# A change to a kernel

A Trainium2 kernel in raw Bass. Each change is traced through the code before it is run; then its result is given, and at the end why.

## The inputs

From the reference program:

~~~python
D_MODEL = 1024
BATCH = 1
SEQ = 512
DEPTH = 2
GRID_W = 64
N_MEM = 256
HEAD_DIM = 64
N_BRANCH = 4
BRANCH_WIDTH = D_MODEL // N_BRANCH
IN_WIDTH = 9 * BRANCH_WIDTH
RET_HEADS = BRANCH_WIDTH // HEAD_DIM
RET_CHUNK = 128
ROPE_THETA = 10000.0
POOL_WINDOWS = (2, 4, 8, 16)
POOL_GROUPS = len(POOL_WINDOWS)
POOL_GROUP_DIM = BRANCH_WIDTH // POOL_GROUPS
NA_HEADS = BRANCH_WIDTH // HEAD_DIM
NA_WIN_ROWS = 8
NA_WIN_COLS = 16
NA_QBLOCK_COLS = 16
NA_KBLOCK_COLS = 2 * NA_QBLOCK_COLS
MEM_HEADS = BRANCH_WIDTH // HEAD_DIM
FF_HIDDEN = -(-8 * D_MODEL // (3 * 256)) * 256
NEG_INF = -1e30
EPS = 1e-6
MEM_LEN = 256
NORM_EPS = 1e-6
BLOCK = 128
SWA_HEADS = 8
SWA_KV_HEADS = 2
SWA_WINDOW = 128
MLA_HEADS = 8
MLA_Q_RANK = 384
MLA_KV_RANK = 256
MLA_NOPE_DIM = 64
MLA_ROPE_DIM = 32
MLA_V_DIM = 64
A_Q = SWA_HEADS * HEAD_DIM
A_KV = SWA_KV_HEADS * HEAD_DIM
EVEN_IN = A_Q + 2 * A_KV + MLA_Q_RANK + MLA_KV_RANK + MLA_ROPE_DIM
DIL_HEADS = D_MODEL // HEAD_DIM
X_HEADS = 4
def setup_inputs(seed=0):
    out = dict(first_inputs(seed))
    for name, value in second_inputs(seed + 1).items():
        if name != "x":
            out[name + "_2"] = value
    return out
def setup_inputs(seed=0):
    import zlib
    import numpy as np
    out = dict(_drawn_inputs(seed))
    spreads = {}
    factors = {'norm_mem_g': 8.0,
     'ret_norm_g': 6.57,
     'pool_scale': 4.115,
     'na_q_norm_g': 8.0,
     'na_k_norm_g': 8.0,
     'na_rpb': 8.0,
     'mem_q_norm_g': 8.0,
     'mem_k_norm_g': 8.0,
     'norm_ffn_g': 2.91,
     'l0_mix_norm_2': 8.0,
     'l0_sinks_2': 64.0,
     'l0_q_norm_2': 8.0,
     'l0_kv_norm_2': 8.0,
     'l0_x_norm_2': 8.0,
     'l0_mem_norm_2': 8.0,
     'l0_ffn_norm_2': 8.0,
     'l1_mix_norm_2': 8.0,
     'l1_x_norm_2': 8.0,
     'l1_mem_norm_2': 8.0,
     'l1_ffn_norm_2': 25.116,
     'final_norm_2': 7.848}
    for name, (base, spread) in spreads.items():
        noise = np.random.default_rng([zlib.crc32(name.encode()), seed]).standard_normal(out[name].shape)
        drawn = base * np.exp(spread * noise) if base else spread * noise
        out[name] = __import__('jax').numpy.asarray(drawn.astype(out[name].dtype))
    for name, factor in factors.items():
        out[name] = (out[name] * factor).astype(out[name].dtype)
    return out
~~~

## The kernel

This version passes the check below. Parts that the changes do not touch are left out, as marked.

~~~python
from contextlib import ExitStack, contextmanager
import numpy as np
import concourse.bass as bass
from concourse import mybir
F32 = mybir.dt.float32
F32R = mybir.dt.float32r
I32 = mybir.dt.int32
ACT = mybir.ActivationFunctionType
ALU = mybir.AluOpType
AX_X = mybir.AxisListType.X
P = 128
D = 1024
S = 512
MEM = 256
HD = 64
KT = D // P
ST = S // P
MT = MEM // P
# ... lines 19 to 29 left out
RW, RA, RD = 4, 4, 2
# ... lines 31 to 33 left out
    at = 0
# ... lines 35 to 47 left out
def chunk_counts():
    ffn = sum(2 * g + KT for g in GROUPS)
    block1 = 24 + 5 * KT + KT + ffn
    even = 20 + KT + 16 + ffn
# ... lines 52 to 64 stand in the diff
class Counts:
    def __init__(self):
        self.n = {}
# ... lines 68 to 70 left out
    def take(self, name):
        i = self.n.get(name, 0)
        self.n[name] = i + 1
        return i
    def at(self, name, i):
        return i + 1 + CREDIT.get(name, 0) + self.loop.get(SAME.get(name, name), 0)
    def last(self, name):
        return self.at(name, self.n.get(name, 0) - 1)
# ... lines 79 to 83 left out
    def repeat(self, eng, times, per):
        first = dict(self.n)
# ... lines 86 to 100 left out
class Signalled:
    def __init__(self, ins, order):
        self.ins, self.order = ins, order
    def then_inc(self, sem, by):
        self.ins.then_inc(sem, by)
        self.order.last, self.order.item = sem, None
        self.order.count(sem)
    def release(self, pa_done, i):
        self.ins.then_inc(pa_done[i % RA], 1)
        self.order.last, self.order.item = pa_done[i % RA], i
class InOrder:
    def __init__(self, eng, counts, nc):
        self.eng, self.counts, self.last, self.item = eng, counts, None, None
        self.vector, self.scalar = nc.vector, nc.scalar
    def count(self, sem):
        given = self.counts.given
        given[sem.name] = given.get(sem.name, 0) + 1
# ... lines 118 to 120 left out
    def wait(self):
        if self.last and self.item is not None:
            self.eng.wait_ge(self.last, self.counts.bank(self.item)[1])
        elif self.last:
            c, name = self.counts, self.last.name
            self.eng.wait_ge(self.last, c.given[name] + CREDIT.get(name, 0) + c.loop.get(SAME.get(name, name), 0))
# ... lines 127 to 153 left out
class Phase:
    def __init__(self, kind, pairs, out, params=None, layer=0):
        self.kind, self.pairs, self.out, self.params, self.layer = kind, pairs, out, params or {}, layer
# ... lines 157 to 177 left out
        return p if self.kind in ("mem", "cross") else p % 2
    def key_tiles(self, i):
        if self.kind in ("dil", "mla"):
# ... lines 181 to 184 left out
    def values(self, vbuf, p, j, kt):
# ... lines 186 to 197 left out
        return vbuf[:, a:a + HD]
    def prepare(self, p):
        return [(self, p, what) for what in self.pieces()]
    def pieces(self):
        return {"dil": ("Cq", "Rq", "Ck", "Rk", "Cv", "Tv"), "cross": ()}[self.kind]
# ... lines 203 to 218 stand in the diff
        [(na, 1, "Nk"), (RET, 0, "Cq")],
        [(RET, 0, "Rq"), (RET, 0, "Ck")],
        [(RET, 0, "Rk"), (RET, 0, "Cg"), (RET, 0, "X")],
        [(RET, 1, "D")],
        [(RET, 1, "X"), (RET, 1, "Cq")],
        [(RET, 1, "Rq"), (RET, 1, "Ck")],
        [(RET, 1, "Rk"), (na, 1, "Cv")],
# ... lines 226 to 234 left out
def second(swa, mla):
    beside = [
        [(LAT, 4, "L")],
        [(swa, 1, "Cq")],
        [(swa, 1, "Rq"), (LAT, 0, "L"), (LAT, 0, "Vs")],
        [(LAT, 0, "V"), (LAT, 1, "L")],
        [(LAT, 2, "L"), (LAT, 0, "NV")],
        [(swa, 2, "Cq"), (LAT, 0, "Qs")],
        [(swa, 2, "Rq"), (swa, 3, "Cq"), (LAT, 0, "Q")],
# ... lines 244 to 271 stand in the diff
    tiles = [(ph, p, a) for ph in phases for p in range(ph.pairs) for a in range(len(ph.tiles))]
    for s in range(0, len(tiles) + 4, 2):
        if s < len(tiles):
            for what in "SN":
                for one in (s, s + 1):
                    yield (what, *tiles[one])
        for one in beside[s // 2]:
            yield ("piece", *one)
        for what, behind in (("T", 2), ("O", 4)):
# ... lines 281 to 291 left out
def schedule(ph, after=()):
# ... lines 293 to 306 left out
        for what, behind in (("T", 2), ("O", 4)):
# ... lines 308 to 310 left out
def build(nc, dram):
    ctx = ExitStack()
    with ctx:
        def sb(name, shape, dt=F32):
            return ctx.enter_context(nc.sbuf_tensor(name, shape, dt))
        def sem(name):
            return ctx.enter_context(nc.semaphore(name))
# ... lines 318 to 323 left out
        w_hi, w_lo = sb("w_hi", [P, RW, 1024], F32R), sb("w_lo", [P, RW, 1024], F32R)
# ... lines 325 to 336 left out
        vbuf = sb("vbuf", [P, 2048])
        work = sb("work", [P, 8, S])
        sm, pr, pt, sg = work[:, 0:4], work[:, 0:5], work[:, 5:7], work[:, 4:8]
        tabs = sb("tabs", [P, S])
        rope = sb("rope", [P, 4, S])
        mats = sb("mats", [P, 5, P])
        ident, blockones, ones, swap64, swap96 = (mats[:, k] for k in range(5))
        par = sb("par", [P, NCOL])
# ... lines 345 to 350 stand in the diff
        acc = qs[:, 1]
        band, band_keys, band_values = mrg[:, 5, 0:2 * P], mrg[:, 6], mrg[:, 7]
        latent_root = (qbuf[:, 3], vbuf[:, S:2 * S])
        mem_sq = b_all[:, KT + 4:KT + 8].rearrange("p a n -> p (a n)").rearrange("p (k n) -> p k n", n=MEM)
        mem_temps = (kbuf[:, 3, 0:MEM], kbuf[:, 3, MEM:2 * MEM])
        mem2_raw = vbuf[:, :].rearrange("p (k n) -> p k n", n=MEM)
        mem2_hl = tuple(m_hi[:, 4 * k:4 * k + 4].rearrange("p a n -> p (a n)").rearrange("p (k n) -> p k n", n=MEM)
# ... lines 358 to 361 left out
        early_values = mrg[:, 2:4].rearrange("p a n -> p (a n)")
        mem2_flat = mrg[:, 4:8].rearrange("p a n -> p (a n)")
        rooted_turns = sq
        rm_early, early_temps = mrg[:, 5, MEM:2 * MEM], (mrg[:, 4, 0:MEM], mrg[:, 4, MEM:2 * MEM])
# ... lines 366 to 368 left out
        turned = work[:, 7]
# ... lines 370 to 380 left out
        pa = [ctx.enter_context(nc.psum_tensor(f"pa{i}", [P, S], F32)) for i in range(RA)]
# ... lines 382 to 385 left out
        turn = sem("pool_turn")
        wsplit = sem("wsplit")
        cdone = sem("cdone")
# ... lines 389 to 393 left out
        pa_full = sem("pa_full")
        pa_done = [sem(f"pa_done{b}") for b in range(RA)]
# ... lines 396 to 417 left out
        rm_full = sem("rm_full")
# ... lines 419 to 432 left out
        def wait_read(eng, n, i):
            b, count = n.bank(i)
            eng.wait_ge(pa_done[b], count)
# ... lines 436 to 438 left out
        def _(sp):
            sp.dma_start(par[:], dram["par"]).then_inc(const_in, 16)
            def load(at, row):
                if at >= RR:
                    sp.wait_ge(wsplit, at - RR + 1)
                sp.dma_start(raw[:, at % RR], dram["w"][row]).then_inc(loaded[at % RR], 16)
            def load_halves(at, row, half):
# ... lines 446 to 451 stand in the diff
                    first += 1
                if last % RR:
                    straight(first, last - 1, ahead)
                    return load(last - 1, last - 1 + ahead)
                with sp.Fori(first // RR, last // RR) as i:
                    for j in range(RR):
                        sp.wait_ge(wsplit, (i - 1) * RR + j + 1)
                        sp.dma_start(raw[:, j], dram["w"][bass.ds(i * RR + j + ahead, 1)].rearrange("a p n -> (a p) n"))\
                          .then_inc(loaded[j], 16)
            load(0, FRONT[0])
            for k in range(KT):
                if k == KT // 2:
                    load(1, FRONT[1])
                sp.dma_start(x[:, k], dram["x"][:, k]).then_inc(x_in[k], 16)
            sp.dma_start(mraw, dram["mem"]).then_inc(aux_in[6], 16)
            sp.dma_start(mats[:], dram["mats"]).then_inc(mats_in, 16)
            n_front = len(FRONT)
            missing = 24 + 5 * KT - n_front
            for l in range(2):
# ... lines 471 to 487 stand in the diff
                pool.wait_ge(loaded[j % RR], (i * (RW // RR) + j // RR + 1) * 16)
                if not first:
                    pool.wait_ge(cdone, (i - 1) * RW + j + 1)
                pool.sem_inc(turn, 1)
                for at in (0, 512):
                    half = slice(at, at + 512)
                    ins = nc.gpsimd.tensor_scalar(w_hi[:, j, half], raw[:, j % RR, half], 1.0, 1.0, ALU.mult, ALU.mult)
# ... lines 495 to 511 left out
        def _(pe):
            n = Counts()
            mm = nc.tensor.matmul
            def next_chunk():
                c = n.take("cdone")
                if c:
                    pe.wait_ge(wsplit, n.at("wsplit", c))
                return c % RW
# ... lines 520 to 522 left out
            def bank_a():
                i = n.take("pa_done")
                wait_read(pe, n, i - RA)
                return pa[i % RA]
# ... lines 527 to 530 left out
            def products(out, weights, acts, first=True, last=True, hold=None, waits=None):
                k_n = len(weights)
                for k in range(k_n):
                    if waits:
                        waits(k)
# ... lines 536 to 545 left out
            H = (h_hi, h_lo)
            B = (b_hi, b_lo)
            MN = (mn_hi, mn_lo)
            EARLY = (mne_hi, mne_lo)
            def act_tile(src, k, cols=slice(None)):
                return src[0][:, k, cols], src[1][:, k, cols]
            def linear(bank, src=H, k_n=KT, k_0=0, width=S, slot=None, w_0=0, hold=None, waits=None):
                s = next_chunk() if slot is None else slot
                split, n.late_split = n.late_split, None
                inside, n.inside = n.inside, []
# ... lines 556 to 562 stand in the diff
                    if starts:
                        wait_first_chunk(k)
                    if split:
                        pe.wait_ge(split_full, split - (k_n - 1 - k))
                    elif own:
                        own(k)
                ins = products(bank[:, 0:width], [w_tile(s, w_0 + k) for k in range(k_n)],
                               [act_tile(src, k_0 + k) for k in range(k_n)], hold=hold, waits=waits)
                assert not inside
                if split and not starts:
# ... lines 573 to 578 stand in the diff
                    i = n.take("sq_used")
                    pe.wait_ge(sq_full, n.at("sq_full", i))
                    mm(bank[:, 0:width], mat, sq[:, i % 2, 0:width], start=(k == 0), stop=(k == k_n - 1))\
# ... lines 582 to 587 left out
            def stream_norm(final=False):
# ... lines 589 to 593 left out
                def sum_up():
# ... lines 595 to 597 left out
                    mm(bank[:, :], ones, pair2[:, last % 2], start=False, stop=True).then_inc(acc_used, 1)
# ... lines 599 to 602 left out
            def rot(mat):
# ... lines 604 to 606 left out
                n.take("pd_full")
                mm(bank[:, :], mat, qs[:, i], start=True, stop=True).then_inc(pd_full, 1)
                return n.take("qk_full")
# ... lines 610 to 616 stand in the diff
                n.qs_item[n.qs_n % 2] = n.n["pa_done"] - 1
                n.qs_n += 1
            def piece(ph, p, what):
                if what in ("Cq", "Ck"):
                    linear(bank_a()).then_inc(cdone, 1)
                    if ph.kind == "cross":
# ... lines 623 to 642 stand in the diff
                    linear(bank_a()).then_inc(cdone, 1)
                elif what == "Cv":
                    linear(bank_a()).then_inc(cdone, 1)
# ... lines 646 to 665 stand in the diff
                elif what == "Rr":
                    n.inside.append(lambda: rot(swap96))
                elif what in ("Qs", "Vs"):
                    pass
                elif what in ("Q", "V"):
                    k_n = 3 if what == "Q" else 2
                    bank = bank_a()
# ... lines 673 to 676 left out
                    ins.then_inc(pa_full, 1)
# ... lines 678 to 684 left out
                elif what == "U":
# ... lines 686 to 690 left out
                    for i in (2 * p, 2 * p + 1):
# ... lines 692 to 697 left out
                        if i < ST - 1:
                            n.take("pa_full")
                            ins.then_inc(pa_full, 1)
# ... lines 701 to 722 left out
                elif what == "Tv":
                    wait_read(pe, n, n.vt_item)
                    for first, last in ((0, 4), (4, 7)) if ph.kind == "na" else ((0, 4),):
                        bank = bank_a()
                        wide = HD if ph.kind == "na" else P
# ... lines 728 to 731 left out
                        ins.then_inc(pa_full, 1)
                elif what in ("Cg", "L"):
                    linear(bank_a()).then_inc(cdone, 1)
                elif what == "Cm":
                    s = next_chunk()
                    if p == 0:
                        pe.wait_ge(split_full, n.latents["NQ"])
                    for j in range(2):
# ... lines 740 to 742 left out
                        ins.then_inc(pa_full, 1)
                    linear(bank_a(), B, 2, 6, slot=s, w_0=6).then_inc(cdone, 1)
# ... lines 745 to 752 left out
            def run(steps):
                base, two = {}, []
                for what, ph, p, a in steps:
# ... lines 756 to 760 left out
                    if what == "S":
                        if a == 0:
                            if (ph.kind, p) in n.ready:
                                pe.wait_ge(qk_full, n.at("qk_full", n.ready.pop((ph.kind, p))))
# ... lines 765 to 767 left out
                            if ph.kind == "cross" and p == 0:
                                for item in n.cross_items:
                                    wait_read(pe, n, item)
# ... lines 771 to 780 left out
                    elif what == "T":
# ... lines 782 to 788 left out
                        ins.then_inc(pa_full, 1)
                    elif what == "O":
# ... lines 791 to 794 left out
                        wait_read(pe, n, base[ph.kind, p, a])
# ... lines 796 to 813 left out
            def retention():
                item = {}
                for i in range(2 * ST + 1):
                    if i < 2 * ST:
                        p, kt = divmod(i, ST)
                        if kt == 0:
                            pe.wait_ge(qk_full, n.at("qk_full", n.ready.pop(("ret", p))))
# ... lines 821 to 829 left out
                    if i >= 1:
# ... lines 831 to 833 left out
                        pe.wait_ge(pd_done, n.at("pd_done", item[i - 1, 1]))
# ... lines 835 to 857 left out
            def residual(src, k_n=KT, prepare=False, each=False):
# ... lines 859 to 864 left out
                with n.repeat(pe, 2, per):
                    for m in range(4):
                        waits = (lambda k: pe.wait_ge(split_full, split - KT + 1 + k)) if each and m == 0 else None
                        linear(bank_d(), src, k_n, hold=lambda: pe.wait_ge(split_full, split), waits=waits)\
# ... lines 869 to 871 left out
            def ffn(last=False, memory2_next=False):
                stream_norm()
                for number, g in enumerate(GROUPS):
                    def up():
                        linear(bank_a()).then_inc(cdone, 1)
                        n.take("late")
                        linear(bank_d()).then_inc(cdone, 1)
# ... lines 879 to 889 left out
                    if ends and memory2_next:
# ... lines 891 to 893 left out
                        mm(bank[:, 0:MEM], ones, mem2_flat[:, 0:MEM], start=True, stop=True).then_inc(pa_full, 1)
# ... lines 895 to 920 left out
            def memory(ph):
                steps = memory_steps(ph.pairs) if ph.layer else early_memory_steps()
                if ph.layer:
# ... lines 924 to 930 stand in the diff
                        piece(ph, m, what)
                        continue
# ... lines 933 to 948 stand in the diff
            pe.wait_ge(set_up, 1)
            for _ in range(12):
                mm(pd[0][:, 0:P], par[:, 0:P], par[:, 0:P], start=True, stop=True)
            def first_memory_root():
                bank = bank_a()
                pe.wait_ge(mem_sq_full, KT)
                for k in range(KT):
                    ins = mm(bank[:, 0:MEM], ones, mem_sq[:, k], start=(k == 0), stop=(k == KT - 1))
                n.take("pa_full")
                ins.then_inc(pa_full, 1)
            for k in range(KT):
                prepared()
            for l in range(2):
                stream_norm()
# ... lines 963 to 969 stand in the diff
                    if l == 0 and k == 3:
                        first_memory_root()
                    piece(*one)
                assert n.n.get("pd_done", 0) % RD == 0
                run(front(mem, na))
# ... lines 975 to 979 left out
            linear(bank_a()).then_inc(cdone, 1)
            note_qs()
            swa, mla = Phase("swa", 4, 0), Phase("mla", 4, 4)
# ... lines 983 to 1017 left out
        def _(act):
# ... lines 1019 to 1024 left out
            def full_a(by_chunk, sums=False):
                i = n.take("pa_done")
                if by_chunk:
                    act.wait_ge(cdone, n.last("cdone"))
                elif sums:
                    for _ in range(sums):
                        k = n.take("summed")
                    act.wait_ge(sq_used, n.at("sq_used", k))
                else:
                    act.wait_ge(pa_full, n.at("pa_full", n.take("pa_full")))
                return i
            def take_a(out, fn=ACT.Copy, by_chunk=True, view=None, **kw):
                if by_chunk:
                    n.take("cdone")
                i = full_a(by_chunk)
                src = pa[i % RA][:, :] if view is None else view(pa[i % RA])
                f(out, src, fn, **kw).release(pa_done, i)
                return i
            def square(src, width=S):
                i = n.take("sq_used")
                act.wait_ge(sq_used, n.free("sq_used", i, 2))
                f(sq[:, i % 2, 0:width], src, ACT.Square).then_inc(sq_full, 1)
            def root(out, size, width=S, k_n=1):
# ... lines 1048 to 1051 left out
                f(out, out, ACT.Exp, scale=-0.5).then_inc(rs_full, 1)
            def hi(dst, src, scale=1.0):
                n.take("split_full")
                f(dst, src, ACT.Copy, scale=scale).then_inc(hi_full, 1)
# ... lines 1056 to 1059 left out
            def exact_root(out, i, width=S, kept=mean, size=D):
# ... lines 1061 to 1065 left out
                f(out, out, ACT.Exp, scale=-0.5).then_inc(rs_full, 1)
            def root_and_square(r, r2, mean_square, scale, **kw):
# ... lines 1068 to 1070 left out
                return f(r2, r, ACT.Square, scale=1.0 if not kw else (0.5 * scale) ** 0.5).then_inc(rs_full, 1)
# ... lines 1072 to 1099 left out
            def head_root(user, width=S):
# ... lines 1101 to 1103 left out
                g = n.take("root")
                i = full_a(False, 1)
                root_and_square(pair2[:, g % 2, 0:width], head_mean[g % 2][:, 0:width], pa[i % RA][:, 0:width], 1.0 / HD,
                                bias=epst[:, 0:1])
# ... lines 1108 to 1113 stand in the diff
                    if ph.kind == "cross":
                        not_here()
                    elif ph.kind in ("na", "mem"):
                        n.take("qk_full")
                        wait_read(act, n, not_here())
                        square(qbuf[:, ph.q_slot(p, 0)] if what == "Cq" else kbuf[:, ph.k_slot(p, 0)])
                    else:
                        to_qs(scale)
                elif what == "Km":
                    n.take("qk_full")
# ... lines 1124 to 1133 stand in the diff
                    act.wait_ge(root_kept, 16)
                    act.wait_ge(dt_part, n.at("dt_part", n.take("dt")))
                    chain(f(lg[:, 1, :], lg[:, 0, :], ACT.Exp, scale=-1.0))
# ... lines 1137 to 1141 left out
                elif what in ("Cv", "Cp"):
                    not_here()
                elif what == "Cg":
                    n.silu.append(not_here())
                elif what in ("Nq", "Nk"):
                    head_root(n.take("turned"), MEM if (ph.kind, what) == ("mem", "Nk") else S)
                elif what == "Md":
                    for k, h in enumerate((h_hi, h_lo)):
# ... lines 1150 to 1160 stand in the diff
                    take_a(vbuf[:, (p % 2) * 512:(p % 2) * 512 + 512], by_chunk=False)
                elif what == "Tv":
                    at = (p % 2) * 1024
                    take_a(vbuf[:, at:at + 512], by_chunk=False)
                    take_a(vbuf[:, at + 512:at + 896], by_chunk=False, view=lambda b: b[:, 0:384])
                elif what == "L":
                    n.latents[p] = not_here()
# ... lines 1168 to 1196 left out
                elif what == "Cm":
# ... lines 1198 to 1202 left out
                    f(kbuf[0:HD, ph.k_slot(p, 0)], bank[0:HD, :], ACT.Copy).then_inc(kcopy, 1)
# ... lines 1204 to 1213 left out
            def run(steps):
                banks = 0
                for what, ph, p, a in steps:
# ... lines 1217 to 1227 left out
                    if what == "S":
# ... lines 1229 to 1235 left out
                        ins = f(pr[:, g % 5, 0:kn * P], src, ACT.Exp, bias=nm[:, g % 4:g % 4 + 1],
                                scale=1.0 if bare else -1.0, accum_out=ls[:, g % 4:g % 4 + 1])
# ... lines 1238 to 1348 left out
                for k in tiles:
                    hi(mn_hi[:, k], mraw[:, k], col(name, k))
            def memory(ph, name):
# ... lines 1352 to 1364 stand in the diff
                act.dma_start(dst, src).then_inc(s, 16)
            def load_mem(name, to=mraw):
                n.take("mem_in")
                load(to, dram[name], aux_in[6])
# ... lines 1369 to 1379 left out
            for l in range(2):
# ... lines 1381 to 1383 left out
                    for k in range(KT):
                        f(mem_sq[:, k], mraw[:, k], ACT.Square).then_inc(mem_sq_full, 1)
                    act.wait_ge(mem_sq_full, KT)
# ... lines 1387 to 1393 stand in the diff
                if l == 0:
                    act.wait_ge(rm_full, 1)
                    load(kept_root, rm_a, root_kept)
                run(front(mem, na))
                load(count, dram["count"], aux_in[3])
                load(poolw, dram["poolw"][l], aux_in[1])
# ... lines 1400 to 1410 left out
                def sines(number):
# ... lines 1412 to 1415 left out
                    if number == 1:
                        act.wait_ge(aux_in[6], 16 * n.n["mem_in"])
                        for k in range(KT):
                            f(mem2_hl[0][:, k], mem2_raw[:, k], ACT.Copy, scale=col("b0_mem", k)).then_inc(mem2_hi, 1)
                        for at in (0, 1024):
                            f(mem2_flat[:, at:at + 1024], vbuf[:, at:at + 1024], ACT.Square).then_inc(mem2_sq, 1)
# ... lines 1422 to 1433 left out
            swa, mla = Phase("swa", 4, 0), Phase("mla", 4, 4)
# ... lines 1435 to 1446 left out
            def cross_and_ffn(l):
                cross = Phase("cross", 4, 4, layer=l)
# ... lines 1449 to 1465 left out
        def _(dve):
# ... lines 1467 to 1478 left out
            def to_t(make, width=S):
                g = n.take("t_full")
                make(t[:, g % 2, 0:width]).then_inc(t_full, 1)
# ... lines 1482 to 1510 left out
            def of_memory(dst, rm):
                n.take("cdone")
                dve.wait_ge(cdone, n.last("cdone"))
                i = n.take("pa_done")
                v.tensor_tensor(dst, pa[i % RA][:, 0:MEM], rm, ALU.mult).release(pa_done, i)
# ... lines 1516 to 1540 left out
            def late_a(dst):
# ... lines 1542 to 1544 left out
                v.tensor_tensor(dst, pa[i % RA][:, :], rx[:, :], ALU.mult).then_inc(late, 1)
            def rooted(dst, grouped=False, scale=None):
# ... lines 1547 to 1549 left out
                src, root = pa[i % RA][:, :], rx[:, :]
                if grouped:
                    src, root = by_column_group(src), by_column_group(root)
# ... lines 1553 to 1575 left out
            def note_a(k=1, is_qs=False):
                for _ in range(k):
                    n.take("pa_done")
                if is_qs:
                    n.qs_item[n.qs_n % 2] = n.n["pa_done"] - 1
                    n.qs_n += 1
            def head_normed(out, gain, width=S):
# ... lines 1583 to 1587 left out
                v.scalar_tensor_tensor(out, rope[:, 3, 0:width], 1.5, out, ALU.subtract, ALU.mult).then_inc(qk_full, 1)
# ... lines 1589 to 1591 left out
            def piece(ph, p, what):
                if what in ("Cq", "Ck"):
                    if ph.kind in ("na", "mem"):
                        rooted(qbuf[:, ph.q_slot(p, 0)] if what == "Cq" else kbuf[:, ph.k_slot(p, 0)],
                               ph.kind == "na")
                    elif ph.kind == "cross":
                        rooted(qbuf[:, p], scale=float(P) ** -0.5)
                    else:
                        n.take("cdone")
                        note_a(1, True)
                elif what == "Cv":
# ... lines 1603 to 1611 stand in the diff
                elif what == "G":
                    l = n.take("rates")
                    dec = par[:, COLS[f"a{l}_decf"]:COLS[f"a{l}_decf"] + 8]
# ... lines 1615 to 1629 left out
                elif what == "Rq":
                    if ph.kind == "mla":
                        roped(qbuf[0:96, ph.q_slot(p, 0)], slice(0, 96), 2, with_root=False).then_inc(qk_full, 1)
# ... lines 1633 to 1636 left out
                elif what == "Rq2":
                    roped(qbuf[0:96, ph.q_slot(p, 1)], slice(0, 96), 2, with_root=False).then_inc(qk_full, 1)
# ... lines 1639 to 1643 left out
                elif what == "Nk":
                    wide = MEM if ph.kind == "mem" else S
                    head_normed(kbuf[:, ph.k_slot(p, 0), 0:wide], ph.params["k"], wide)
                elif what in ("Md", "Rc"):
                    pass
                elif what == "Mk":
# ... lines 1650 to 1659 stand in the diff
                    n.take("cdone")
                    note_a(1, True)
                elif what == "Rr":
                    roped(kbuf[HD:96, 0], slice(HD, 96), 2).then_inc(qk_full, 1)
                elif what in ("Qs", "Vs"):
                    pass
                elif what in ("Q", "V"):
                    note_a()
                elif what in ("NQ", "NV"):
# ... lines 1669 to 1676 left out
                    for k in tiles:
                        gain = col("b0_qn", k) if k < 3 else col("b0_kvn", k - 3)
                        one = k + up, to_t(lambda o: scaled(o, crope[:, k], gain, r)), out
# ... lines 1680 to 1710 left out
            def run(steps):
                gs = {}
                for what, ph, p, a in steps:
# ... lines 1714 to 1740 left out
                    elif what == "N":
                        g = gs[ph.kind, p, a]
                        one = slice(g % 4, g % 4 + 1)
# ... lines 1744 to 1770 left out
            def retention(l):
                first = n.n["pv_done"]
                dve.wait_ge(pv_done, n.at("pv_done", first - 1))
                for i in range(2 * ST + 1):
                    if i < 2 * ST:
# ... lines 1776 to 1779 left out
                        if i >= 2:
                            dve.wait_ge(pv_done, n.at("pv_done", first + 2 * (i - 2) + 1))
# ... lines 1782 to 1815 left out
            def pool_steps(l):
# ... lines 1817 to 1822 left out
                for m in range(2):
# ... lines 1824 to 1826 left out
                    base = lambda rows, a, b: flat(m, a, b, rows)
# ... lines 1828 to 1878 left out
            def ffn(next_name, between=None, beside=None):
                stream_norm()
                for number, g in enumerate(GROUPS):
                    def up(j):
# ... lines 1883 to 1894 left out
                        else:
                            one = bass.ds(j, 1)
# ... lines 1897 to 1940 left out
            def memory(ph, name):
                if ph.layer:
                    memory_norm(name)
                stream_norm()
# ... lines 1945 to 1954 stand in the diff
            chain(v.memset(epst[:, 1:2], 1.0))
            dve.wait_ge(const_in, 16)
            for b in range(RA):
# ... lines 1958 to 2013 left out
            for l in range(2):
# ... lines 2015 to 2018 left out
                if l:
                    dve.wait_ge(root_back, 16)
# ... lines 2021 to 2027 stand in the diff
                    piece(*one)
                run(front(mem, na))
# ... lines 2030 to 2046 left out
            swa, mla = Phase("swa", 4, 0), Phase("mla", 4, 4)
# ... lines 2048 to 2050 left out
            roped(band_keys, slice(0, P), 0, with_root=False, turns=rooted_turns).then_inc(qk_full, 1)
# ... lines 2052 to 2064 left out
            def cross_and_ffn(l):
                cross = Phase("cross", 4, 4, layer=l)
# ... lines 2067 to 2091 left out
    out, at = [], 0
# ... lines 2093 to 2101 left out
def _stream(a):
# ... lines 2103 to 2118 left out
    def cross(l):
# ... lines 2120 to 2154 left out
def _params(a):
# ... lines 2156 to 2175 left out
    row = np.arange(P)
# ... lines 2177 to 2209 left out
def _na_bias(rpb):
# ... lines 2211 to 2214 left out
    for b in range(4):
# ... lines 2216 to 2219 left out
        row = kr[None] - qr[:, None] + 7
# ... lines 2221 to 2245 left out
~~~

## The check

Each version is built for the chip and then run in the instruction-level simulator with its race detector on. The run must end, and the outputs must be finite and agree with the reference within bounds. A version can fail by a data race, a semaphore race, a deadlock, NaN or inf, wrong values, a read of memory that it has not written, or a refusal by the build. The simulator fills memory that was never written with NaN and refuses most reads of bytes that still belong to an earlier tile.

## Change 1, to the kernel above

~~~diff
--- before.py
+++ after.py
@@ -52,13 +52,13 @@
     odd = 24 + KT + 16 + ffn
     return block1, even, odd
 NCHUNK = 2 * chunk_counts()[0] + chunk_counts()[1] + chunk_counts()[2]
-FRONT = [0, 1, 7, 4, 2, 3, 5, 8, 6, 9, 10, 12, 13, 15, 16, 17, 11, 19, 14, 18, 20, 21, 24, 25, 26, 27]
+FRONT = [0, 1, 7, 4, (2, 0), (2, 1), 5, 8, 6, 9, 10, 12, 13, 15, 16, 17, 11, 19, 14, 18, 20, 21, 24, 25, 26, 27]
 for _m in range(1, KT):
     FRONT += [24 + 5 * _m + b for b in range(4)] + [23 + 5 * _m]
 FRONT.append(23 + 5 * KT)
 LAYER = chunk_counts()[0]
-SECOND = [0, 2, 1, 9, 10, 3, 6, 7, 8, 4, 5, 11, 12, 36, 32, 13, 37, 33, 14, 34, (20, 0), 15, 35, (22, 0), 16, 38,
-          (24, 0), 39, (26, 0), (20, 1), (22, 1), (24, 1), (26, 1), 28, 29, 30, 31]
+SECOND = [0, 2, 1, 9, 10, 3, 6, 7, 8, 4, 5, 11, 12, 36, 37, 13, (32, 0), (32, 1), 38, 14, (34, 0), (34, 1),
+          (20, 0), 15, 39, (22, 0), 16, (24, 0), (26, 0), (20, 1), (22, 1), (24, 1), (26, 1), 28, 29, 30, 31]
 NLOADED = NCHUNK - 2 * (24 + 5 * KT - len(FRONT)) - 3
 CREDIT = {"pd_done": RD, "sq_used": 2, "acc_part": 2, "qk_full": 2, "e_full": 0, "pv_done": 2}
 SAME = {"wsplit": "cdone", "sx_full": "acc_part", "hi_full": "split_full", "sq_full": "sq_used", "mrg_full": "mrg"}
@@ -203,16 +203,17 @@
 RET, LAT = Phase("ret", 2, 0), Phase("latents", 1, 0)
 CROSS = Phase("cross", 4, 4)
 def memory_steps(tiles):
-    return [("Cq", 0), ("Cq", 1), ("Cq", 2), ("Cq", 3), ("V", 0), ("V", 1), ("VT", 0), ("V", 2), ("VT", 1), ("V", 3),
-            ("VT", 2), ("K", 0), ("VT", 3), ("K", 1), ("K", 2), ("K", 3)]
+    return [("Cq", 0), ("Cq", 1), ("Cq", 2), ("Cq", 3), ("V", 0), ("V", 1), ("V", 2), ("V", 3),
+            ("K", 0), ("K", 1), ("K", 2), ("K", 3)]
 def early_memory_steps():
     return [("Cq", m) for m in range(4)]
-def before_front(mem, na):
+def before_front(mem, na, l):
+    turn = [(mem, 0, "Tr")] if l == 0 else []
     return [(mem, 0, "Cq"), (mem, 1, "Cq"), (na, 0, "Cq"), (mem, 0, "Nq"), (mem, 1, "Nq"), (na, 0, "Nq"),
-            (mem, 0, "Km"), (mem, 0, "Vm"), (mem, 1, "Vm"), (mem, 0, "Tm"), (mem, 0, "Nk"), (mem, 1, "Km")]
+            (mem, 0, "Km"), (mem, 0, "Vm"), *turn, (mem, 1, "Vm"), (mem, 0, "Nk"), (mem, 1, "Km")]
 def front(mem, na):
     beside = [
-        [(mem, 0, "Dl"), (mem, 1, "Tm"), (na, 0, "Ck"), (mem, 1, "Nk")],
+        [(mem, 0, "Dl"), (na, 0, "Ck"), (mem, 1, "Nk")],
         [(na, 0, "Cv"), (na, 0, "Nk")],
         [(na, 1, "Cq"), (na, 0, "Tv"), (RET, 0, "G")],
         [(na, 1, "Nq"), (na, 1, "Ck"), (RET, 0, "D")],
@@ -244,28 +245,27 @@
         [(LAT, 0, "Kr")],
         [(swa, 3, "Rq"), (LAT, 0, "U"), (CROSS, 0, "Md"), (LAT, 0, "NQ")],
         [(LAT, 1, "U"), (LAT, 1, "NQ")],
-        [(CROSS, 0, "Kx"), (LAT, 2, "NQ")],
-        [(LAT, 0, "Rr"), (CROSS, 0, "Vx"), (LAT, 3, "NQ")],
+        [(CROSS, 0, "Kx"), (LAT, 2, "NQ"), (CROSS, 0, "Tr")],
+        [(LAT, 0, "Rr"), (CROSS, 1, "Kx"), (LAT, 3, "NQ")],
         [(mla, 0, "Cm")],
-        [(mla, 0, "Rq"), (mla, 0, "Rq2"), (CROSS, 1, "Kx"), (LAT, 0, "Rc")],
-        [(CROSS, 1, "Vx"), (CROSS, 0, "Tx")],
-        [(mla, 1, "Cm"), (CROSS, 1, "Tx")],
+        [(mla, 0, "Rq"), (mla, 0, "Rq2"), (CROSS, 0, "Vx"), (CROSS, 1, "Vx"), (LAT, 0, "Rc")],
+        [(CROSS, 2, "Kx")],
+        [(mla, 1, "Cm")],
         [],
-        [(mla, 1, "Rq"), (mla, 1, "Rq2"), (CROSS, 2, "Vx")],
-        [(LAT, 0, "A"), (CROSS, 2, "Tx")],
+        [(mla, 1, "Rq"), (mla, 1, "Rq2"), (CROSS, 2, "Vx"), (CROSS, 3, "Vx")],
+        [(LAT, 0, "A")],
         [(LAT, 1, "A")],
         [(mla, 2, "Cm")],
-        [(mla, 2, "Rq"), (mla, 2, "Rq2"), (CROSS, 3, "Vx")],
-        [(LAT, 2, "A"), (CROSS, 3, "Tx")],
+        [(mla, 2, "Rq"), (mla, 2, "Rq2"), (CROSS, 3, "Kx")],
+        [(LAT, 2, "A")],
         [(LAT, 3, "A")],
         [(mla, 3, "Cm")],
-        [(mla, 3, "Rq"), (mla, 3, "Rq2"), (CROSS, 2, "Kx")],
-        [(LAT, 4, "A")],
+        [(mla, 3, "Rq"), (mla, 3, "Rq2"), (LAT, 4, "A")],
         [(LAT, 5, "A")],
-        [(CROSS, 3, "Kx"), (CROSS, 0, "Mk")],
-        [(LAT, 6, "A")],
+        [],
+        [(LAT, 6, "A"), (CROSS, 0, "Mk")],
         [(LAT, 7, "A")],
-        [], [], [],
+        [], [], [], [],
     ]
     return one_run((swa, mla), beside)
 def one_run(phases, beside):
@@ -345,6 +345,7 @@
         epst = sb("epst", [P, 2])
         nm, ls, rl, es = (sb(n, [P, 4]) for n in ("nm", "ls", "rl", "es"))
         lg = sb("lg", [P, 5, 8])
+        rm_cols = sb("rm_cols", [P, 2, MT])
         sgain = sb("sgain", [P, 4])
         rm_a, rm_x = vbuf[:, 2048 - MEM:2048], rope[:, 2, 0:MEM]
         nsink = sb("nsink", [P, 8])
@@ -446,6 +447,11 @@
                 sp.wait_ge(wsplit, at - RR + 1)
                 part = dram["w"][row:row + 2, :, 512 * half:512 * half + 512].rearrange("a p n -> p a n")
                 sp.dma_start(raw[:, at % RR].rearrange("p (a n) -> p a n", a=2), part).then_inc(loaded[at % RR], 16)
+            def load_any(at, base, row):
+                if isinstance(row, int):
+                    load(at, base + row)
+                else:
+                    load_halves(at, base + row[0], row[1])
             def straight(first, last, ahead):
                 if first % RR:
                     load(first, first + ahead)
@@ -471,17 +477,19 @@
                 begin = l * (LAYER - missing)
                 for k, row in enumerate(FRONT):
                     if l or k >= RR:
-                        load(begin + k, l * LAYER + row)
+                        load_any(begin + k, l * LAYER, row)
                     if l == 0 and k == RR:
                         sp.dma_start(rope[:, 0:2], dram["rope1"]).then_inc(rope_in, 16)
                 straight(begin + n_front, (l + 1) * (LAYER - missing), (l + 1) * missing)
             begin = 2 * (LAYER - missing)
             for k, row in enumerate(SECOND):
-                if isinstance(row, int):
-                    load(begin + k, 2 * LAYER + row)
-                else:
-                    load_halves(begin + k, 2 * LAYER + row[0], row[1])
-            straight(begin + len(SECOND), NLOADED, 2 * missing + 3)
+                load_any(begin + k, 2 * LAYER, row)
+            ahead = 2 * missing + 3
+            values = NCHUNK - (chunk_counts()[2] - 24 - KT) + 4
+            straight(begin + len(SECOND), values - ahead, ahead)
+            for c in range(4):
+                load_halves(values - ahead + c, values + 2 * (c // 2), c % 2)
+            straight(values - ahead + 4, NLOADED, ahead)
         @block.gpsimd
         def _(pool):
             def split(i, j, first):
@@ -556,7 +564,7 @@
                 starts = n.n["cdone"] == 1
                 own = waits
                 def waits(k):
-                    if inside and k in (3, 5):
+                    if inside and k in ((3, 5) if k_n == KT else (1, 3)):
                         turn = inside.pop(0)
                         if turn:
                             turn()
@@ -573,6 +581,30 @@
                     n.sum_up()
                 return ins
             n.late_split, n.inside = None, []
+            def values_of_memory(c, memory, waits=None):
+                s = next_chunk()
+                if c % 2 == 0:
+                    n.value_bank = bank_a()
+                inside, n.inside = n.inside, []
+                for k in range(KT // 2):
+                    for i in range(MT):
+                        at = slice(P * i, P * i + P)
+                        mh, ml = (m[:, KT // 2 * (c % 2) + k, at] for m in memory)
+                        for e, (a, b) in enumerate(((mh, w_hi), (mh, w_lo), (ml, w_hi))):
+                            weights = b[:, s].rearrange("p (a k n) -> p k a n", a=2, n=P)[:, k]
+                            ins = mm(n.value_bank[:, 2 * P * i:2 * P * i + 2 * P], a, weights,
+                                     start=(c % 2 == 0 and k == 0 and i == 0 and e == 0),
+                                     stop=(c % 2 == 1 and k == KT // 2 - 1 and i == MT - 1 and e == 2))
+                    if inside and k in (1, 2):
+                        inside.pop(0)()
+                assert not inside
+                ins.then_inc(cdone, 1)
+            def turn_root(root):
+                bank = bank_a()
+                n.take("pa_full")
+                for i in range(MT):
+                    ins = nc.tensor.transpose(bank[:, P * i:P * i + P], root[:, P * i:P * i + P], ident)
+                ins.then_inc(pa_full, 1)
             def square_sum(k_n, mat, width=S, bank=None):
                 bank = bank or bank_a()
                 for k in range(k_n):
@@ -610,7 +642,6 @@
             n.qs_item = [0, 0]
             n.qs_n = 0
             n.ready = {}
-            n.vm_item = {}
             n.cross_items = []
             n.latents = {}
             def note_qs():
@@ -623,20 +654,17 @@
                         n.cross_items = n.cross_items[-7:] + [n.n["pa_done"] - 1]
                     elif ph.kind not in ("na", "mem"):
                         note_qs()
-                elif what in ("Km", "Vm"):
+                elif what == "Km":
                     bank = bank_a()
-                    if (what, p) == ("Km", 0):
+                    if p == 0:
                         pe.wait_ge(split_full, n.last("split_full"))
                     linear(bank, MN, width=MEM).then_inc(cdone, 1)
-                    n.vm_item[p] = n.n["pa_done"] - 1 if what == "Vm" else n.vm_item.get(p)
-                elif what == "Tm":
-                    bank = bank_a()
-                    n.take("pa_full")
-                    wait_read(pe, n, n.vm_item[p])
-                    for i in range(MT):
-                        ins = nc.tensor.transpose(bank[:, P * i:P * i + P],
-                                                  turned[:, MEM * p + P * i:MEM * p + P * i + P], ident)
-                    ins.then_inc(pa_full, 1)
+                elif what == "Vm":
+                    values_of_memory(p, MN)
+                elif what == "Tr":
+                    if ph.kind == "mem":
+                        pe.wait_ge(rm_full, 1)
+                    turn_root(rm_a if ph.kind == "mem" else rm_early)
                 elif what in ("D", "X", "Dl", "G"):
                     pass
                 elif what in ("Cp", "Z"):
@@ -646,20 +674,13 @@
                     n.vt_item = n.n["pa_done"] - 1
                 elif what in ("Md", "Mk", "Rc"):
                     pass
-                elif what in ("Kx", "Vx"):
+                elif what == "Kx":
                     bank = bank_a()
-                    if (what, p) == ("Kx", 0):
+                    if p == 0:
                         pe.wait_ge(mem2_back, 32)
                     linear(bank, EARLY, width=MEM).then_inc(cdone, 1)
-                    n.vm_item[p] = n.n["pa_done"] - 1 if what == "Vx" else n.vm_item.get(p)
-                elif what == "Tx":
-                    bank = bank_a()
-                    n.take("pa_full")
-                    wait_read(pe, n, n.vm_item[p])
-                    at = MEM * (p % 2)
-                    for i in range(MT):
-                        ins = nc.tensor.transpose(bank[:, P * i:P * i + P], turned[:, at + P * i:at + P * i + P], ident)
-                    ins.then_inc(pa_full, 1)
+                elif what == "Vx":
+                    values_of_memory(p, EARLY)
                 elif what == "Kr":
                     linear(bank_a()).then_inc(cdone, 1)
                     note_qs()
@@ -924,7 +945,6 @@
                     for m in range(KT):
                         n.take("split_full")
                 split = n.last("split_full")
-                item = {}
                 n.cross_items.clear()
                 for what, m in steps:
                     if what == "Cq":
@@ -933,16 +953,7 @@
                     if (what, m) == ("V", 0):
                         pe.wait_ge(split_full, split)
                     if what == "V":
-                        linear(bank_a(), MN, width=MEM).then_inc(cdone, 1)
-                        item[m] = n.n["pa_done"] - 1
-                    elif what == "VT":
-                        bank = bank_a()
-                        n.take("pa_full")
-                        wait_read(pe, n, item[m])
-                        for i in range(MT):
-                            ins = nc.tensor.transpose(bank[:, P * i:P * i + P], work[:, 4 + m % 2, P * i:P * i + P],
-                                                      ident)
-                        ins.then_inc(pa_full, 1)
+                        values_of_memory(m, MN)
                     else:
                         linear(bank_a(), MN, width=MEM).then_inc(cdone, 1)
                         n.cross_items = n.cross_items[-7:] + [n.n["pa_done"] - 1]
@@ -963,7 +974,7 @@
                 for m in range(KT):
                     n.take("split_full")
                 mem, na = Phase("mem", 2, 6), Phase("na", 2, 4)
-                for k, one in enumerate(before_front(mem, na)):
+                for k, one in enumerate(before_front(mem, na, l)):
                     if l == 0 and k == 2:
                         pe.wait_ge(mats_in, 16)
                         n.sum_up()
@@ -1108,6 +1119,18 @@
             def not_here():
                 n.take("cdone")
                 return n.take("pa_done")
+            def values_of_memory(c, out, wide, which, first=0):
+                n.take("cdone")
+                if c % 2 == 0:
+                    n.value_item = n.take("pa_done")
+                    return
+                i = n.value_item
+                act.wait_ge(cdone, n.last("cdone"))
+                for k in range(MT):
+                    at = first + wide * k + P * (c - 1)
+                    ins = f(out[:, at:at + 2 * P], pa[i % RA][:, 2 * P * k:2 * P * k + 2 * P], ACT.Copy,
+                            scale=rm_cols[:, which, k:k + 1])
+                ins.release(pa_done, i)
             def piece(ph, p, what):
                 if what in ("Cq", "Ck"):
                     scale = {"dil": 0.125, "swa": 0.125}.get(ph.kind, 1.0) if what == "Cq" else 1.0
@@ -1124,10 +1147,10 @@
                     wait_read(act, n, not_here())
                     square(kbuf[:, p, 0:MEM], MEM)
                 elif what == "Vm":
-                    not_here()
-                elif what == "Tm":
-                    take_a(vbuf[:, 1024:1024 + MT * 256].rearrange("p (i c) -> p i c", i=MT)[:, :, p * P:p * P + P],
-                           by_chunk=False, view=lambda b: b[:, 0:MT * P].rearrange("p (i c) -> p i c", i=MT))
+                    values_of_memory(p, vbuf, 2 * P, 0, first=1024)
+                elif what == "Tr":
+                    take_a(rm_cols[:, int(ph.kind == "cross")], by_chunk=False,
+                           view=lambda b: b[:, 0:MT * P].rearrange("p (i c) -> p c i", i=MT)[:, 0])
                 elif what == "Dl":
                     load(distance, dram["delta"], aux_in[2])
                 elif what == "G":
@@ -1150,11 +1173,10 @@
                         load(h[:, 0:4].bitcast(F32), kept_mem2[k], mem2_back)
                 elif what == "Mk":
                     pass
-                elif what in ("Kx", "Vx"):
+                elif what == "Kx":
                     not_here()
-                elif what == "Tx":
-                    take_a(early_values.rearrange("p (i c) -> p i c", i=MT)[:, :, p * P:p * P + P],
-                           by_chunk=False, view=lambda b: b[:, 0:MT * P].rearrange("p (i c) -> p i c", i=MT))
+                elif what == "Vx":
+                    values_of_memory(p, early_values, 4 * P, 1)
                 elif what == "Tv" and ph.kind == "swa":
                     take_a(band_values, by_chunk=False)
                 elif what == "Tv" and ph.kind != "na":
@@ -1352,13 +1374,11 @@
                 if ph.layer:
                     memory_norm(name)
                 stream_norm()
-                wide = ph.pairs * P
                 for what, m in memory_steps(ph.pairs) if ph.layer else early_memory_steps():
                     if what == "Cq":
                         piece(ph, m, what)
-                    elif what == "VT":
-                        take_a(vbuf[:, 0:MT * wide].rearrange("p (i c) -> p i c", i=MT)[:, :, m * P:m * P + P],
-                               by_chunk=False, view=lambda b: b[:, 0:MT * P].rearrange("p (i c) -> p i c", i=MT))
+                    elif what == "V":
+                        values_of_memory(m, vbuf, 4 * P, 1)
                     else:
                         not_here()
             def load(dst, src, s):
@@ -1387,7 +1407,7 @@
                 act.wait_ge(split_full, n.last("split_full"))
                 load(nabias[:], dram["nabias"][l], aux_in[0])
                 mem, na = Phase("mem", 2, 6), Phase("na", 2, 4)
-                for k, one in enumerate(before_front(mem, na)):
+                for k, one in enumerate(before_front(mem, na, l)):
                     if l == 0 and k == 3:
                         exact_root(rm_a, full_a(False), MEM, kept=mem_temps[0])
                     piece(*one)
@@ -1603,9 +1623,10 @@
                     rooted(turned, ph.kind == "na")
                 elif what == "Km":
                     of_memory(kbuf[:, p, 0:MEM], rm_a)
-                elif what == "Vm":
-                    of_memory(turned[:, MEM * p:MEM * p + MEM], rm_a)
-                elif what == "Tm":
+                elif what in ("Vm", "Vx"):
+                    n.take("cdone")
+                    note_a(1 - p % 2)
+                elif what == "Tr":
                     note_a()
                 elif what in ("Dl", "X"):
                     pass
@@ -1650,10 +1671,6 @@
                     chain(v.tensor_copy(rm_x, rm_early))
                 elif what == "Kx":
                     of_memory(early_keys[:, p], rm_early)
-                elif what == "Vx":
-                    of_memory(turned[:, MEM * (p % 2):MEM * (p % 2) + MEM], rm_early)
-                elif what == "Tx":
-                    note_a()
                 elif what == "L":
                     rooted(crope[:, p])
                 elif what == "Kr":
@@ -1945,10 +1962,9 @@
                 for what, m in memory_steps(ph.pairs) if ph.layer else early_memory_steps():
                     if what == "Cq":
                         piece(ph, m, what)
-                    elif what == "VT":
-                        note_a()
                     elif what == "V":
-                        of_memory(work[:, 4 + m % 2, 0:MEM], rm_x)
+                        n.take("cdone")
+                        note_a(1 - m % 2)
                     else:
                         of_memory(kbuf[:, m, 0:MEM], rm_x)
             chain(v.memset(epst[:, 0:1], EPS))
@@ -2021,7 +2037,7 @@
                 mem = Phase("mem", 2, 6, {"q": sgain[:, 2 * l + 1:2 * l + 2], "k": col(f"a{l}_mk")})
                 na = Phase("na", 2, 4, {"q": sgain[:, 2 * l:2 * l + 1], "k": col(f"a{l}_nak")}, l)
                 n.pool, n.pool_item = pool_steps(l), []
-                for k, one in enumerate(before_front(mem, na)):
+                for k, one in enumerate(before_front(mem, na, l)):
                     if l == 0 and k == 3:
                         note_a()
                         exact_root(rm_a, MEM, kept=mem_temps[0], step=mem_temps[1], end=rm_full)
~~~

### Trace

1. Hunks in order.
- FRONT: rows 2, 3 become half pairs `(2, 0), (2, 1)`. SECOND is reordered, with halves for rows 32 to 35.
- `memory_steps` loses VT. `before_front` gains `l` and a "Tr" for layer 0, and loses Tm.
- `second`'s beside list moves Kx, Vx, A and Mk, and adds `(CROSS, 0, "Tr")`.
- New `rm_cols` [P, 2, MT].
- SP: `load_any`, and the final `straight` is cut in two around four half loads.
- - PE: `linear` pops inside items at (1, 3) when `k_n` is not KT; new `values_of_memory` and `turn_root`; Vm, Vx, V replaced, Tr new; `item` and `vm_item` removed.
- ACT: `values_of_memory`, Tr, Vx and V. DVE: only counting for V kinds.

2. Does the load order still match consumption? Layers 0 and 1: Cq, Cq, na Cq, Km, Vm0, Vm1, Km1 take 0, 1, 7, 4, (2,0), (2,1), 5, which is FRONT's start. FRONT's length is unchanged, so `missing` and `NLOADED` stand. Only k 0 and 1 are loaded by the direct `load(0, FRONT[0])` and `load(1, FRONT[1])`, and both are integers. The halves sit at k = 4 and 5, so the unconditional wait in `load_halves` has a positive count.

3. SECOND from row 36 on: Kx0 36, Kx1 37, Cm0 13, Vx0 (32,0), Vx1 (32,1), Kx2 38, Cm1 14, Vx2 and Vx3 (34,0), (34,1), A0 (20,0), Cm2 15, Kx3 39, A2 (22,0), Cm3 16, A4 (24,0), A6 (26,0). The new beside list reads in just that order, if even A pieces take the chunk, as the old list implies. The length is 13 + 9 + 7 + 8 = 37, as before (13 + 7 + 9 + 8). The listed beside part has 27 entries before and after, so `beside[s // 2]` keeps its range.

4. Tail loads. `chunk_counts()[2]` is 24 + KT + 16 + ffn, so `values` is NCHUNK − 16 − ffn + 4: past four Cq rows, the first value row. In the even layer the same block is Cq 28 to 31, V 32 to 35, K 36 to 39, which agrees. `ahead` is row minus index. Index `values - ahead + c` loads rows `values + 2 * (c // 2)`, half `c % 2`; c = 0..3 gives (values, 0), (values, 1), (values+2, 0), (values+2, 1). The second `straight` starts at row values + 4, the first key row. Slots follow `at % RR`, so `loaded` counts keep step with the splitter. Indices are contiguous.

5. Half layout. A slot holds (a, 512) for two rows, each 512 being four k tiles of 128. `"p (a k n) -> p k a n"` with a = 2, n = 128 gives k = 4; `[:, k]` is [128, 2, 128], 256 moving columns, with a the column tile. The stationary operand is `m[:, 4*(c%2)+k, at]`, [128, 128 tokens]. For c = 0, k = 0 it takes D tile 0; for c = 1, k = 3, tile 7. Output columns 256i to 256i+255 fit one bank: 2 × 256 fp32 is 2 KiB.

6. Start flags: is i = 1 ever accumulated onto stale data? Start is true only at c even, k = 0, i = 0, e = 0. The Trainium skill (PSUM) says this clears bits over the whole 2 KiB bank in the quadrants written, all four here. The first i = 1 matmul finds clear bits and overwrites; later ones add. No second start enters that bank before c odd ends: Tr takes another bank, and rot writes a pd bank. Columns of the two groups are disjoint. Sound.

7. Counting on three engines. PE takes cdone per chunk and a bank only at even c. ACT takes cdone each time and pa_done at even c. DVE does `note_a(1 - p % 2)`: 1 at even, 0 at odd. Tr is bank_a plus pa_full on PE, `take_a(by_chunk=False)` on ACT, `note_a()` on DVE. In layer 1 of the front, no Tr on any engine, since all three call `before_front(mem, na, l)`. The pa count now changes by other than a multiple of RA; `bank` and `repeat` are left out, but banks come from the running item on every engine, so printed lines show no fixed phase.

8. Can the held bank deadlock? Vm0 takes item b, Tr b + 1, then Vm1 finishes b. RA = 4, so nothing between needs b free. Vx pairs and V pairs are adjacent. ACT's release comes after Vm1's cdone, which waits on chunk splitting, any rots and, in layer 0, what Tr ahead of it on PE waits for: `rm_full` and the earlier item of its own bank. No cycle.

9. Root columns. Every partition of rm_a holds the same row, as it comes from a ones matmul. Transposing block i puts rm[token] in each column, and `"p (i c) -> p c i"`[:, 0] picks two columns into `rm_cols[:, 0]`, [P, 2]. PE waits `rm_full` 1, raised by DVE at k == 3, before it depends on any Tr. ACT writes rm_cols in Tr before reading it as `scale` in Vm1. Same-engine read after write needs a wait; the write carries `release`, which sets `order.last`, and `InOrder.wait` waits on that bank's count. Whether `f` calls it is in left-out lines, though the class exists for exactly that.

10. Cross Tr reads `rm_early` with no wait of its own. Its writer is in the preceding block's ffn. By then PE has passed later waits, such as `split_full` for the latents and S waits on `qk_full`, fed by later work of the writing engines. band occupies only mrg[:, 5, 0:256], and Mk still reads rm_early later, so the bytes are alive. No failure shows.

11. Destination bytes. Vm: 1024 + 256k, 256 wide, ending at 1536, below rm_a at 1792, and equal to the old (i c) layout. Cross: 512k + 128(c−1) for c = 1, 3 gives 0 and 256, the old layout with 512 columns. The moved Kx2 writes `early_keys[:, 2]` earlier; its definition is left out. Kx3 and Mk remain before any cross use, with Mk after the last Rq.

12. The two `f` copies per value bank: only the last carries the release. Both read the same bank on ScalarE, whose queue the Trainium skill (PSUM) calls strict FIFO; the second finishing stands for the first if completion follows that order. PE reaches layer-1 values through K2 and K3's bank_a, which wait on the V items, a and a + 1, under RA = 4.

13. Inside items. mla Rq and Rq2 leave rots for Vx0 and Vx2, popped at k = 1 and 2, then `assert not inside`. `linear` guards `if turn`, while here `inside.pop(0)()` does not; a None entry would break it. The one printed append is a lambda; the Rq appends are left out. A4 has four k tiles per half chunk, and (1, 3) pops two before its end.

14. PE's removed waits on `vm_item` guarded `turned` and work[:, 4:6], which no memory value now uses. `Copy` with a [P, 1] scale is already used by `hi`.

15. Weighing: orders, counts, layouts and bits close. The riskiest new access is the two-chunk value bank, closed by the single start and the release after the odd chunk's cdone. Residual doubt lies in rm_early's indirect ordering, the unsignalled first copy and unseen early_keys. The forecast is a pass.

Verdict before the run: it passes the check (chance of passing: 79 in 100).

### Result

The version passed the check.

## Why change 1 passed

A near version read memory that it had not written, or went out of bounds:

~~~text
RuntimeError: Attempt to read data for sbuf tensor rm_cols (id: 36) accessed memory that's uninitialized
~~~

From that version to this one:

~~~diff
--- before.py
+++ after.py
@@ -211,5 +211,5 @@
     turn = [(mem, 0, "Tr")] if l == 0 else []
     return [(mem, 0, "Cq"), (mem, 1, "Cq"), (na, 0, "Cq"), (mem, 0, "Nq"), (mem, 1, "Nq"), (na, 0, "Nq"),
-            (mem, 0, "Km"), (mem, 0, "Vm"), (mem, 1, "Vm"), *turn, (mem, 0, "Nk"), (mem, 1, "Km")]
+            (mem, 0, "Km"), (mem, 0, "Vm"), *turn, (mem, 1, "Vm"), (mem, 0, "Nk"), (mem, 1, "Km")]
 def front(mem, na):
     beside = [
@@ -1123,6 +1123,8 @@
                 n.take("cdone")
                 if c % 2 == 0:
+                    n.value_item = n.take("pa_done")
                     return
-                i = full_a(True)
+                i = n.value_item
+                act.wait_ge(cdone, n.last("cdone"))
                 for k in range(MT):
                     at = first + wide * k + P * (c - 1)
@@ -1624,5 +1626,5 @@
                 elif what in ("Vm", "Vx"):
                     n.take("cdone")
-                    note_a(p % 2)
+                    note_a(1 - p % 2)
                 elif what == "Tr":
                     note_a()
@@ -1963,5 +1965,5 @@
                     elif what == "V":
                         n.take("cdone")
-                        note_a(m % 2)
+                        note_a(1 - m % 2)
                     else:
                         of_memory(kbuf[:, m, 0:MEM], rm_x)
~~~

The easiest place to break is `rm_cols`. ACT's `values_of_memory` returns at even `c` and at odd `c` reads `scale=rm_cols[:, which, k:k + 1]`. Only "Tr" writes that buffer.

In the passing order, `(mem, 0, "Vm"), *turn, (mem, 1, "Vm")`, ACT copies the transposed root into `rm_cols[:, 0]` before Vm 1 uses it. Layer 1 has no Tr and reuses those columns.

The near version placed `*turn` after `(mem, 1, "Vm")`, so Vm 1 read columns that nothing had written. That matches the message, which names `rm_cols` as uninitialized.

Moving Tr between the two halves also required new bank numbers. PE takes the value bank b at even `c`, so Tr gets b + 1. The line `n.value_item = n.take("pa_done")` at even `c` keeps ACT on b. Taking it at odd `c`, as before, would have given ACT b for Tr and b + 1 for the values (that mix was not run). DVE's `note_a(1 - p % 2)` follows the same numbering.

The deciding rule, that a read must follow a write in ACT's code order, comes from the code and the message.

On a chip. No chip run of this version is shown, and a pass in the simulator leaves that open.

The trace in hindsight. The forecast was right. Step 9 decided it: Tr writes `rm_cols` before Vm 1 reads it, which is the order that the near version lacked. Steps 7 and 8 add the bank numbering.

Step 14 is false where it says "PE's removed waits on `vm_item` guarded `turned` and work[:, 4:6]". `vm_item` guarded only `turned`; `work[:, 4 + m % 2]` was guarded by `wait_read(pe, n, item[m])`. Both readers are gone, so nothing follows from it.

Recounted and correct: 37 SECOND entries, 27 beside entries, the end of the values at 1536 and the start of `rm_a` at 1792.

Steps 7, 9, 10, 11 and 13 rested partly on left-out lines. The pass settles, for the simulator, the ACT wait before `rm_cols` is read, the order of `rm_early`, the earlier `early_keys` write, the unsignalled first copy and the unguarded `inside.pop(0)()`.

To carry over. When a scale moves into a new buffer and an accumulation spans two chunks, check that the step writing the scale precedes the chunk whose copy reads it. Check also that every engine numbers the bank at the same chunk once another bank's step stands between the two.
